# A change to a kernel

A Trainium2 kernel in Tile. Each change is traced through the code before it is run; then its result is given, and at the end why.

## The inputs

From the reference program:

~~~python
D_MODEL = 1024
BATCH = 1
SEQ = 1024
DEPTH = 1
DEC_BATCH = 8
DEC_SEQ = 4
PAST_LEN = 8192
PAGE_SIZE = 128
D_A = D_MODEL
HEAD_A = 64
N_HEADS_A = D_A // HEAD_A
DECAY_LORA = 64
ICLR_LORA = 64
GATE_LORA = 128
RWKV_COLS = 3 * D_A + DECAY_LORA + ICLR_LORA + GATE_LORA
GN_EPS = HEAD_A * 1e-5
D_LRU = D_MODEL
LRU_BLOCKS = 16
LRU_BS = D_LRU // LRU_BLOCKS
CONV_W = 4
LRU_C = 8.0
N_IN = RWKV_COLS + 2 * D_LRU + 2 * D_MODEL
D_FF = ((8 * D_MODEL // 3 + 255) // 256) * 256
ALPHA = (2.0 * DEPTH) ** 0.25
BETA = (8.0 * DEPTH) ** -0.25
LN_EPS = 1e-5
kernel_name = "rwkv7_rglru_gated_hybrid_step"
~~~

The reference program's inputs, by name, type and shape:

~~~text
x_prompt: float32 [1, 1024, 1024]
x_sample: float32 [8, 4, 1024]
state_shift: float32 [1, 8, 1024]
state_wkv: float32 [1, 8, 16, 64, 64]
state_conv: float32 [1, 8, 3, 1024]
state_lru: float32 [1, 8, 1024]
w_in: float32 [1, 1024, 7424]
tmix_mu: float32 [1, 3328]
w0: float32 [1, 1024]
w2_decay: float32 [1, 64, 1024]
a0: float32 [1, 1024]
a2_iclr: float32 [1, 64, 1024]
g2_gate: float32 [1, 128, 1024]
k_k: float32 [1, 1024]
k_a: float32 [1, 1024]
r_k: float32 [1, 16, 64]
lnx_g: float32 [1, 1024]
lnx_b: float32 [1, 1024]
conv_w: float32 [1, 4, 1024]
conv_b: float32 [1, 1024]
lru_wa: float32 [1, 16, 64, 64]
lru_ba: float32 [1, 16, 64]
lru_wi: float32 [1, 16, 64, 64]
lru_bi: float32 [1, 16, 64]
lru_lambda: float32 [1, 1024]
w_o: float32 [1, 1024, 1024]
ln1_g: float32 [1, 1024]
ln1_b: float32 [1, 1024]
w_ffn_gate: float32 [1, 1024, 2816]
w_ffn_up: float32 [1, 1024, 2816]
w_ffn_down: float32 [1, 2816, 1024]
ln2_g: float32 [1, 1024]
ln2_b: float32 [1, 1024]
~~~

## The kernel

This version passes the check below. Parts that the changes do not touch are left out, as marked.

~~~python
import math
from contextlib import ExitStack
import concourse.bass as bass
import concourse.tile as tile
from concourse import mybir
from concourse._compat import with_exitstack
F32 = mybir.dt.float32
F32R = mybir.dt.float32r
I32 = mybir.dt.int32
AF = mybir.ActivationFunctionType
OP = mybir.AluOpType
AX = mybir.AxisListType.X
PSUM = bass.MemoryType.PSUM
DRAM = bass.MemoryType.DRAM
ALPHA = 2.0 ** 0.25
GN_EPS = 64e-5
LN_EPS = 1e-5
DMA_OUT_IN = 7.0
DECAY_SCALE = -0.5 * math.exp(-0.5)
SH, SO, ZO, PO, W = 20, 28, 60, 64, 576
J_R, J_K, J_V, J_LW, J_LG, J_XB, J_GB, J_GA, J_GATEB = 0, 8, 16, 24, 25, 26, 34, 42, 50
(V_W0, V_A0, V_KK, V_KA, V_RK, V_LXG, V_LXB, V_CW0, V_CW1, V_CW2, V_CW3, V_CB, V_BA, V_BI,
 V_LAM, V_L1G, V_L1B) = range(17)
(D_W0H, D_A0H, D_KKH, D_NKK, D_KAH, D_KAQ, D_BAH, D_BIH, D_SP4, D_NSP4) = range(10)
C_ID, C_MP, C_SCAN, C_MS, C_MX, C_MB, C_SEL, C_BONES, C_N = 0, 128, 256, 768, 832, 896, 904, 906, 1034
class Free:
    def __init__(self, tiles):
        self.free = list(tiles)
    def get(self):
        return self.free.pop(0)
    def put(self, *ts):
        self.free.extend(ts)
class Task:
    def __init__(self, gen, prio, ready):
        self.gen, self.prio, self.ready = gen, prio, ready
        self.base = ready
        self.pe = 0.0
class Ticker:
    BACKLOG = 1.0
    def __init__(self):
        self.tasks = []
        self.t = {"PE": 0.0, "ACT": 0.0, "DVE": 0.0}
        self.main = self.cur = Task(None, 0, 0.0)
        self.flags = set()
    def op(self, e, cost):
        c = self.cur
        at = max(self.t[e], c.base, 0.0 if e == "PE" else c.pe)
        if c is self.main and e != "PE":
            at = max(at, self.t["PE"])
        self.t[e] = at + cost
        if e == "PE":
            c.pe = self.t[e] + 0.1
        c.ready = max(c.ready, self.t[e] + 0.08)
    def add(self, gen, prio=1):
        self.tasks.append(Task(gen, prio, self.t["PE"]))
        self.tasks.sort(key=lambda x: x.prio)
    def tick(self):
        ran = False
        prev = self.cur
        for task in list(self.tasks):
            now = self.t["PE"]
            if task.ready > now + 0.1:
                continue
            if task.prio > 0 and max(self.t["ACT"], self.t["DVE"]) > now + self.BACKLOG:
                continue
            self.cur = task
            task.base = task.ready
            task.pe = 0.0
            ran = True
            try:
                d = next(task.gen)
# ... lines 72 to 76 left out
    def idle(self):
        if not self.tick() and self.tasks:
            self.t["PE"] = max(self.t["PE"] + 0.1, min(x.ready for x in self.tasks))
        else:
            self.t["PE"] += 0.05
    def wait(self, *names):
        n = 0
        while not all(x in self.flags for x in names):
            self.idle()
            n += 1
            assert n < 100000, names
    def drain(self):
        n = 0
        while self.tasks:
            self.idle()
            n += 1
            assert n < 100000
@with_exitstack
def tile_hybrid_step(ctx: ExitStack, tc: tile.TileContext, I, O):
# ... lines 96 to 98 left out
    keep = ctx.enter_context(tc.tile_pool(name="keep", bufs=1))
    dram = ctx.enter_context(tc.tile_pool(name="dram", bufs=1, space=DRAM))
    psp = ctx.enter_context(tc.tile_pool(name="psp", bufs=1, space=PSUM))
    banks = [psp.tile([128, 512], F32, name=f"bank{i}") for i in range(8)]
    mgd = dram.tile([8, 128, 1056], F32, name="mgd")
    def size(ap):
        n = 1
        for d in ap.shape[1:]:
            n *= d
        return n
    def A(out, in_, func=AF.Copy, scale=1.0, bias=0.0):
        aps = (not isinstance(scale, float)) + (not isinstance(bias, float))
        tk.op("ACT", 0.093 * (1 + aps) + size(out) / 1200.0)
        return act.activation(out, in_, func, bias=bias, scale=scale)
    def dcost(out, fast=False):
        tk.op("DVE", 0.07 + size(out) / (1920.0 if fast else 960.0))
    def TT(out, a, b, op):
        dcost(out)
        return dve.tensor_tensor(out, a, b, op=op)
    def STT(out, a, s, b, op0, op1):
        dcost(out)
        return dve.scalar_tensor_tensor(out, a, s, b, op0=op0, op1=op1)
    def TS(out, a, s0, s1=None, op0=OP.mult, op1=None):
        dcost(out, True)
        if op1 is None:
            return dve.tensor_scalar(out, a, s0, None, op0=op0)
        return dve.tensor_scalar(out, a, s0, s1, op0=op0, op1=op1)
    def TC(out, a):
        dcost(out)
        return dve.tensor_copy(out, a)
    def RED(out, a):
        dcost(a)
        return dve.tensor_reduce(out, a, op=OP.add, axis=AX)
    def SCAN(out, a, b, init):
        dcost(out)
        return dve.tensor_tensor_scan(out, a, b, init, op0=OP.mult, op1=OP.add)
    def MM(out, lhsT, rhs, start, stop, **kw):
        m, n = lhsT.shape[1], size(rhs)
        tk.op("PE", max(n, 0.8 * m) / 2400.0 if lhsT.dtype == F32R else 4 * max(m, n) / 2400.0)
        return pe.matmul(out, lhsT, rhs, start=start, stop=stop, **kw)
    def TR(out, in_, idn):
        tk.op("PE", 0.107)
        return pe.transpose(out, in_, idn)
    tk = Ticker()
    tick, F = tk.tick, tk.flags
    cst = keep.tile([128, C_N], F32, name="cst")
    sp.dma_start(cst, I["cst"])
    ident = cst[:, C_ID:C_ID + 128]
    class Weights:
        def __init__(self, p, srcs, nraw=2, nsplit=2):
            self.srcs = srcs
            self.raw = [p.tile([128, 8, 128], F32, name=f"wraw{i}") for i in range(nraw)]
            self.h = [p.tile([128, 8, 128], F32R, name=f"wh{i}") for i in range(nsplit)]
            self.l = [p.tile([128, 8, 128], F32R, name=f"wl{i}") for i in range(nsplit)]
            self.nl = 0
            self.parts = 0
            self.fill(0)
        def fill(self, upto):
            while self.nl < len(self.srcs) and self.nl < upto + len(self.raw):
                src, nk = self.srcs[self.nl]
                pool.dma_start(self.raw[self.nl % len(self.raw)][:, :nk], src)
                self.nl += 1
        PARTS = 2
# ... lines 162 to 176 left out
        def get(self, j):
            while self.parts < self.PARTS * (j + 1):
                self.split_part()
            tk.t["PE"] = max(tk.t["PE"], self.ready)
            return self.h[j % len(self.h)], self.l[j % len(self.l)]
        def ahead(self, j, done):
            part = self.parts - self.PARTS * (j + 1)
            if part < self.PARTS and done >= (part + 0.5) / (self.PARTS + 1):
                self.split_part()
    with ExitStack() as zctx:
        zp = zctx.enter_context(tc.tile_pool(name="z", bufs=1))
        def T(name, shape, dt=F32):
            return zp.tile(shape, dt, name=name)
# ... lines 190 to 205 left out
        def load_x(p):
            src, c0 = (I["xA"], 0) if p == 0 else (I["xB"], 44)
            for k in range(8):
                t = temps.get()
                sp.dma_start(t[:, c0:556], src[:, k])
                A(xh[:, k, c0:556], t[:, c0:556])
                TT(xl[:, k, c0:556], t[:, c0:556], xh[:, k, c0:556].bitcast(F32), OP.subtract)
                temps.put(t)
# ... lines 214 to 240 left out
        def V(v, q):
            return vec[:, v, q:q + 1]
        def D(d, q):
            return dv[:, d, q:q + 1]
# ... lines 245 to 252 left out
        pp = T("pp", [128, 8 * 65 + 40])
        arm = T("arm", [128, 2, 8, 2, 2, 64])
        bk = T("bk", [128, 2, 8, 2, 64])
        rb = T("rb", [128, 2, 8, 64])
# ... lines 257 to 262 left out
        n2 = T("n2", [128, 32])
        sus = [T(f"su{i}", [128, 2, 2, 2, 64]) for i in range(3)]
        xss = [T(f"xs{i}", [128, 2, 64]) for i in range(1)]
        sps = [T(f"sp{i}", [128, 2, 64]) for i in range(1)]
# ... lines 267 to 285 left out
        scrN = dram.tile([68, 1024], F32, name="scrN")
        scrZ = dram.tile([68, 1024], F32, name="scrZ")
        scrT = dram.tile([64, 1024], F32, name="scrT")
        ssd = dram.tile([2, 2, 2, 8, 32], F32, name="ssd")
        sss = dram.tile([2, 2, 32], F32, name="sss")
# ... lines 291 to 303 left out
        G = Free([banks[0], banks[1]])
# ... lines 305 to 307 left out
        SLOT = 4
        def gemm_tile(idx, p, j, consume):
            wh, wl = wst.get(idx)
            rw = j < 26
            pieces = ((0 if rw else 8, 300), (300, 556)) if p == 0 else ((44, 556),)
            slot = SLOT if p == 0 else 3
            for pi, (c0, c1) in enumerate(pieces):
                ps = G.get()
                n = 0
                for k in range(8):
                    for a, b in ((wh, xh), (wh, xl), (wl, xh)):
                        MM(ps[:, :c1 - c0], a[:, k], b[:, k, c0:c1], start=n == 0, stop=n == 23)
                        n += 1
                        if n % slot == 0:
                            wst.ahead(idx, (24 * pi + n) / (24 * len(pieces)))
                            tick()
                consume(c0 + SH, c1 + SH, ps, pi == len(pieces) - 1)
# ... lines 325 to 346 left out
        def evac(dst, func=AF.Copy, scale=1.0, done=None):
            def f(t0, t1, ps, last):
                A(dst[:, t0:t1], ps[:, :t1 - t0], func, scale=scale)
                if last and done:
                    done()
            return f
        def span(p):
            return slice(SO if p == 0 else PO, W)
        def pieces(p):
            return ((SO, 320), (320, W)) if p == 0 else ((PO, W),)
        def bg_mm(p, lhsT, rhs, use):
            for t0, t1 in pieces(p):
                while not Bk.free:
                    yield
                ps = Bk.get()
                MM(ps[:lhsT.shape[1], :t1 - t0], lhsT, rhs[:, t0:t1], start=True, stop=True)
                yield
                use(t0, t1, ps)
                Bk.put(ps)
            yield
        def get_temp():
            while not temps.free:
                yield
            return temps.get()
        def wkv(u):
            p, pr = units[u]
            sl = span(p)
            la, vz = las[u % 2], vzs[u % 2]
            while u > 0 and (u - 1, "p2") not in F:
                yield
            for i in range(2):
# ... lines 378 to 407 left out
                if i == 0:
                    while u > 0 and not ((u - 1, "chain") in F and (u - 1, "samp") in F and (u - 1, "fin") in F):
                        yield
                A(pc[:, i], ppp[:, :, 64])
# ... lines 412 to 428 left out
                    nb = 68 if p == 0 else 64
                    sp.dma_start(n2[0:64], ssd.rearrange("h f i c t -> (h f i c) t"))
                    if p == 0:
                        sp.dma_start(n2[64:68], sss.rearrange("i h t -> (i h) t"))
                STT(t1[:, sl], k[:, sl], D(D_KKH, q), t1[:, sl], OP.mult, OP.mult)
                yield
                for h in range(2):
                    s = slice(64 * h, 64 * h + 64)
                    STT(bk[s, i, :, h, :], t4[s, PO:W].rearrange(ch, t=64), 1.0,
                        t1[s, PO:W].rearrange(ch, t=64), OP.add, OP.mult)
                    STT(arm[s, i, :, h, 0, :], k[s, PO:W].rearrange(ch, t=64), D(D_NKK, q)[s],
                        ppp[s, :, 0:64], OP.mult, OP.mult)
                    TT(arm[s, i, :, h, 1, :], r[s, PO:W].rearrange(ch, t=64), ppp[s, :, 1:65], OP.mult)
                    yield
                if p == 0:
                    STT(bks[:, i, 0], t4[:, SO:ZO], 1.0, t1[:, SO:ZO], OP.add, OP.mult)
                    STT(ars[:, i, 0], k[:, SO:ZO], D(D_NKK, q), pps[:, 0:32], OP.mult, OP.mult)
                    TT(ars[:, i, 1], r[:, SO:ZO], pps[:, 8:40], OP.mult)
                temps.put(t1, t4, t5, t6)
                yield
            F.add((u, "ew"))
            TS(n2[0:nb], n2[0:nb], 1e-24, None, op0=OP.max)
            tk.op("DVE", 0.3)
            dve.reciprocal(n2[0:nb], n2[0:nb])
            for i in range(2):
                for h in range(2):
                    for cg in range(2):
                        while not Bk.free:
                            yield
                        ps = Bk.get()
                        pv = ps.rearrange("p (c t) -> p c t", t=128)
                        hb = slice(64 * h, 64 * h + 64)
                        ho = slice(64 - 64 * h, 128 - 64 * h)
                        for c in range(4):
                            MM(pv[:, c], bk[hb, i, 4 * cg + c].rearrange("p a t -> p (a t)"),
                                      arm[hb, i, 4 * cg + c, h].rearrange("p a t -> p (a t)"),
                                      start=True, stop=True)
                        yield
                        cs = slice(4 * cg, 4 * cg + 4)
                        A(nz[hb, i, cs], pv[hb, :, 0:64])
                        TT(arm[ho, i, cs, h].rearrange("p c a t -> p c (a t)"), pv[ho],
                           maskP[ho, None, :].to_broadcast([64, 4, 128]), OP.mult)
                        TT(rb[hb, i, cs], pv[hb, :, 64:128],
                           maskP[hb, None, 64:128].to_broadcast([64, 4, 64]), OP.mult)
                        Bk.put(ps)
            if p == 0:
                while not Bk.free:
                    yield
                ps = Bk.get()
                for i in range(2):
                    for h in range(2):
                        hb = slice(64 * h, 64 * h + 64)
                        MM(ps[hb, 64 * i:64 * i + 64], bks[hb, i].rearrange("p a t -> p (a t)"),
                                  ars[hb, i].rearrange("p a t -> p (a t)"), start=True, stop=True)
                yield
                TT(scs, ps[:, 0:128].rearrange("p (i t) -> p i t", i=2),
                   maskS[:, None, :].to_broadcast([128, 2, 64]), OP.mult)
                Bk.put(ps)
            blk = "(g c) (s t) -> g s c t"
            vN = scrN[0:64].rearrange(blk, g=4, t=32)
            vZ = scrZ[0:64].rearrange(blk, g=4, t=32)
            vT = scrT.rearrange(blk, g=4, t=32)
            def part(g):
                f = g % 2
                return nz[32 * g:32 * g + 32, :, :, 32 * f:32 * f + 32].rearrange("p i c t -> p (i c) t")
            for g in range(4):
                sp.dma_start(vN[g], part(g))
            if p == 0:
                for i in range(2):
                    for h in range(2):
                        sp.dma_start(scrN[64 + 2 * i + h].rearrange("(s t) -> s t", s=32),
                                     scs[64 * h:64 * h + 32, i, 0:32])
            sp.dma_start(bn[0:nb], scrN[0:nb].rearrange("c (s t) -> c s t", s=32))
            pool.memset(bt[0:nb], 0.0)
            pool.memset(bt[0:nb].rearrange("p t j -> p (t j)")[:, 0:1024:33], 1.0)
            for i in range(2):
                for h in range(2):
                    pool.memset(nz[64 * h + 32:64 * h + 64, i, :, 0:32], 0.0)
            yield DMA_OUT_IN
            TT(bn[0:nb], bn[0:nb], n2[0:nb, None, :].to_broadcast([nb, 32, 32]), OP.mult)
            for s in range(31):
                m = 31 - s
                tmp = btmp[0:nb, 0:m * (s + 1)].rearrange("p (t j) -> p t j", j=s + 1)
                TT(tmp, bn[0:nb, s, s + 1:32].rearrange("p (t o) -> p t o", o=1).to_broadcast([nb, m, s + 1]),
                   bt[0:nb, s:s + 1, 0:s + 1].to_broadcast([nb, m, s + 1]), OP.mult)
                TT(bt[0:nb, s + 1:32, 0:s + 1], bt[0:nb, s + 1:32, 0:s + 1], tmp, OP.add)
                if s % 2 == 1:
                    yield
            TT(bt[0:nb], bt[0:nb], n2[0:nb, None, :].to_broadcast([nb, 32, 32]), OP.mult)
            sp.dma_start(scrT, bt[0:64].rearrange("p t j -> p (t j)"))
            TC(bn[0:nb], bt[0:nb].rearrange("p t j -> p j t"))
            sp.dma_start(scrZ[0:nb], bn[0:nb].rearrange("p j t -> p (j t)"))
            for h in range(2):
                sp.dma_start(tdv[64 * h:64 * h + 32].rearrange("p i c t -> p (i c) t"), vT[2 * h])
            for g in (1, 3, 0, 2):
                sp.dma_start(part(g), vZ[g])
            if p == 0:
                for i in range(2):
                    for h in range(2):
                        sp.dma_start(zs[64 * h:64 * h + 32, i],
                                     scrZ[64 + 2 * i + h].rearrange("(s t) -> s t", s=32))
            yield DMA_OUT_IN
            while len(Bk.free) < 2:
                yield
            pa, pb = Bk.get(), Bk.get()
            for i in range(2):
                for c in range(8):
                    o = 32 * (8 * i + c)
                    for h in range(2):
                        a, b = slice(64 * h, 64 * h + 32), slice(64 * h + 32, 64 * h + 64)
                        MM(pa[b, o:o + 32], nz[a, i, c, 32:64], tdv[a, i, c], start=True, stop=True)
                    if c == 3:
                        yield
            yield
            for h in range(2):
                b = slice(64 * h + 32, 64 * h + 64)
                A(tdv[b].rearrange("p i c t -> p (i c t)"), pa[b])
            yield
            for i in range(2):
                for c in range(8):
                    o = 32 * (8 * i + c)
                    for h in range(2):
                        a, b = slice(64 * h, 64 * h + 32), slice(64 * h + 32, 64 * h + 64)
                        MM(pb[a, o:o + 32], tdv[b, i, c], nz[b, i, c, 32:64], start=True, stop=True)
                    if c == 3:
                        yield
            yield
            for h in range(2):
                a = slice(64 * h, 64 * h + 32)
                A(nz[a, :, :, 32:64].rearrange("p i c t -> p (i c) t"),
                  pb[a].rearrange("p (c t) -> p c t", t=32))
            Bk.put(pa, pb)
            if p == 0:
                tk.add(sample(u), 1)
            else:
                F.add((u, "samp"))
            while (u, "v") not in F:
                yield
            mv = bank_m.rearrange("p (x t) -> p x t", t=128)
            def ahead(c):
                if c >= 0:
                    for i in range(2):
                        TS(bkh[c % 2][:, i], bk[:, i, c], pc[:, i, c:c + 1], None, op0=OP.mult)
                m = 128 if c < 7 else 64
                for i in range(2):
                    TR(mv[0:m, i], vz[:, i, PO + 64 * c:PO + 64 * c + m], ident)
                if c >= 0:
                    for i in range(2):
                        TR(mv[:, 2 + i], bkh[c % 2][:, i].rearrange("p a t -> p (a t)"), ident)
            def ahead_evac(c):
                if c >= 0:
                    A(sus[c % 3][0:64, :, :, 1, :],
                      mv[0:64, 0:2, None, 64:128].to_broadcast([64, 2, 2, 64]))
                if c < 7:
                    A(sus[(c + 1) % 3][64:128, :, :, 0, :],
                      mv[64:128, 0:2, None, 0:64].to_broadcast([64, 2, 2, 64]))
                if c >= 0:
                    A(bkt[c % 2], mv[:, 2:4])
            ahead(-1)
            yield
            ahead_evac(-1)
            for h in range(2):
                hb = slice(64 * h, 64 * h + 64)
                if p == 0:
                    dve.memset(sus[0][hb, :, 0, h, :], 0.0)
                else:
                    A(sus[0][hb, :, 0, h, :], sst[hb, 2 * pr:2 * pr + 2])
            ahead(0)
            yield
            ahead_evac(0)
            yv = bank_y.rearrange("p (s i h v) -> p s i h v", s=2, i=2, h=2)
            cx = bank_c[:, 0:128].rearrange("p (i v) -> p i v", i=2)
            cu = bank_c[:, 128:256].rearrange("p (i v) -> p i v", i=2)
            cs_ = bank_c[:, 256:512].rearrange("p (i h v) -> p i h v", i=2, h=2)
            xs, spt = xss[0], sps[0]
            def rbu(c, h):
                hb = slice(64 * h, 64 * h + 64)
                par = slice(64 * (c % 2), 64 * (c % 2) + 64)
                for i in range(2):
                    MM(yv[par, (c // 2) % 2, i, h], rb[hb, i, c], sus[c % 3][hb, i, 1, h],
                              start=False, stop=True, skip_group_check=True)
            def y_done(c):
                rbu(c, 1)
                if c % 4 == 3:
                    while not ybs.free:
                        yield
                    yb = ybs.get()
                    A(yb, bank_y.rearrange("p (g v) -> p g v", v=64))
                    tk.add(finish(u, c // 4, yb), 2)
            for c in range(8):
                su, sn = sus[c % 3], sus[(c + 1) % 3]
                par = slice(64 * (c % 2), 64 * (c % 2) + 64)
                slot = (c // 2) % 2
                for h in range(2):
                    hb = slice(64 * h, 64 * h + 64)
                    for i in range(2):
                        MM(cx[hb, i], arm[:, i, c, h, 0], su[:, i, 0, h], start=True, stop=True)
                A(xs, cx)
                if c:
                    yield from y_done(c - 1)
                for i in range(2):
                    for h in range(2):
                        MM(yv[par, slot, i, h], arm[:, i, c, h, 1], su[:, i, 0, h],
                                  start=c % 4 < 2 and i == 0 and h == 0, stop=False, skip_group_check=True)
                for h in range(2):
                    hb = slice(64 * h, 64 * h + 64)
                    TT(spt[hb], su[hb, :, 0, h], pc[hb, :, c:c + 1].to_broadcast([64, 2, 64]), OP.mult)
                yield
                for h in range(2):
                    hb = slice(64 * h, 64 * h + 64)
                    for i in range(2):
                        MM(cu[hb, i], nz[hb, i, c], xs[hb, i], start=True, stop=True)
                A(su[0:64, :, 1, 0], cu[0:64])
                TC(su[64:128, :, 1, 1], cu[64:128])
                yield
                rbu(c, 0)
                for i in range(2):
                    MM(cs_[:, i].rearrange("p h v -> p (h v)"), bkt[c % 2][:, i],
                              su[:, i, 1].rearrange("p h v -> p (h v)"), start=True, stop=True)
                for h in range(2):
                    hb = slice(64 * h, 64 * h + 64)
                    to = sn[hb, :, 0, h] if c < 7 else sst[hb, 2 * pr:2 * pr + 2]
                    TT(to, cs_[hb, :, h], spt[hb], OP.add)
                if c < 7:
                    ahead(c + 1)
                yield
                if c < 7:
                    ahead_evac(c + 1)
                yield
            TR(bank_c[0:64, 0:128], sst[:, 2 * pr], ident)
            yield from y_done(7)
            if p == 1:
                for i in range(2):
                    pool.dma_start(O["wkv_p"][2 * pr + i], sst[:, 2 * pr + i])
            F.add((u, "chain"))
        def group_norm(y, ng):
            g3 = gss.get()
            s, v, t = [g3[:, x, 0:ng] for x in range(3)]
            bc = [128, ng, 64]
            RED(s, y)
            TS(s, s, 1.0 / 64, None, op0=OP.mult)
            TT(y, y, s.rearrange("p (g o) -> p g o", o=1).to_broadcast(bc), OP.subtract)
            sq = yield from get_temp()
            sqv = sq[:, 0:64 * ng].rearrange("p (g v) -> p g v", v=64)
            A(sqv, y, AF.Square)
            yield
            RED(v, sqv)
            temps.put(sq)
            TS(v, v, 1.0 / 64, GN_EPS, op0=OP.mult, op1=OP.add)
            TS(s.bitcast(I32), v.bitcast(I32), 1, None, op0=OP.logical_shift_right)
            TS(s.bitcast(I32), s.bitcast(I32), -1.0, float(0x5F3759DF), op0=OP.mult, op1=OP.add)
            for _ in range(3):
                TT(t, s, s, OP.mult)
                TT(t, t, v, OP.mult)
                TS(t, t, -0.5, 1.5, op0=OP.mult, op1=OP.add)
                TT(s, s, t, OP.mult)
            TT(y, y, s.rearrange("p (g o) -> p g o", o=1).to_broadcast(bc), OP.mult)
            gss.put(g3)
            yield
        def gate_out(u, y1, c0, n):
            p, pr = units[u]
            la, vz, sg = las[u % 2], vzs[u % 2], sgs[p]
            cs = slice(c0, c0 + n)
            while not Bk.free:
                yield
            pbo = Bk.get()
            bo = pbo[:, 0:2 * n].rearrange("p (i t) -> p i t", i=2)
            for i in range(2):
                MM(bo[:, i], bones, rkk[:, i, cs], start=True, stop=True)
            yield
            tb = yield from get_temp()
            bv = tb[:, 0:2 * n].rearrange("p (i t) -> p i t", i=2)
            TT(bv, bo, vz[:, :, cs], OP.mult)
            TT(y1, y1, bv, OP.add)
            temps.put(tb)
            for i in range(2):
                MM(bo[:, i], la[:, i, 1], sg[:, cs], start=True, stop=True)
            yield
            TT(y1, y1, bo, OP.mult)
            Bk.put(pbo)
            while (u, "p2") not in F:
                yield
            STT(y1, ta[:, :, cs], 1.0, y1, OP.add, OP.mult)
            TT(y1, y1, ge[:, :, cs], OP.add)
            o = 1024 if c0 == SO else 512 * p + c0 - PO
            for i in range(2):
                pool.dma_start(mgd[2 * pr + i, :, o:o + n], y1[:, i])
            yield
        def finish(u, cg, yb):
            p, pr = units[u]
            yield from group_norm(yb, 8)
            while not (Bk.free and y1s.free):
                yield
            ps, y1 = Bk.get(), y1s.get()
            yv = yb.rearrange("p (s i h) v -> p s i (h v)", s=2, i=2)
            pv = ps.rearrange("p (i s t) -> p i s t", i=2, s=2)
            for i in range(2):
                for s in range(2):
                    TR(pv[:, i, s], yv[:, s, i], ident)
            yield
            for i in range(2):
                q = 2 * pr + i
                A(y1[:, i], ps[:, 256 * i:256 * i + 256], AF.Identity, V(V_LXG, q), V(V_LXB, q))
            Bk.put(ps)
            ybs.put(yb)
            yield from gate_out(u, y1, PO + 256 * cg, 256)
            y1s.put(y1)
            if cg == 1:
                while p == 0 and (u, "samp") not in F:
                    yield
                F.add((u, "fin"))
        def sample(u):
            p, pr = units[u]
            vz = vzs[u % 2]
            while (u, "v") not in F:
                yield
            while not Bk.free:
                yield
            ps = Bk.get()
            ax = yield from get_temp()
            arx = ax[:, 0:512].rearrange("p (b t) -> p b t", b=8)
            for i in range(2):
                TC(v4, vz[:, i, None, SO:ZO].to_broadcast([128, 4, 32]))
                TT(arx.rearrange("p b (s t) -> p b s t", t=8),
                   ars[:, i].rearrange("p a (s t) -> p (a s) t", t=8)[:, None].to_broadcast([128, 8, 8, 8]),
                   maskX.to_broadcast([128, 8, 8, 8]), OP.mult)
                TR(ps[:, 0:128], v4.rearrange("p a t -> p (a t)"), ident)
                TC(v4.rearrange("p (c a) t -> p c (a t)", c=2),
                   bks[:, i].rearrange("p a t -> p (a t)")[:, None, :].to_broadcast([128, 2, 64]))
                TR(ps[:, 128:256], v4.rearrange("p a t -> p (a t)"), ident)
                yield
                for h in range(2):
                    b = slice(64 * h + 32, 64 * h + 64)
                    A(uvs[b], ps[b, 64 * h:64 * h + 64])
                    hb = slice(64 * h, 64 * h + 64)
                    A(bkts[hb], ps[hb, 128 + 64 * h:192 + 64 * h])
                yield
                xy = ps[:, 256:320]
                for h in range(2):
                    hb = slice(64 * h, 64 * h + 64)
                    kb = slice(64 * h + 32, 64 * h + 64)
                    for b in range(8):
                        MM(xy[hb], arx[hb, b], s0t[hb, i, b], start=b == 0, stop=False,
                                  skip_group_check=True)
                    MM(xy[hb], scs[kb, i], uvs[kb], start=False, stop=False, skip_group_check=True)
                    yield
                A(xsm, xy)
                yield
                for h in range(2):
                    a = slice(64 * h, 64 * h + 32)
                    MM(ps[a, 320:384], zs[a, i], xsm[a], start=True, stop=True)
                yield
                for h in range(2):
                    a = slice(64 * h, 64 * h + 32)
                    A(uvs[a], ps[a, 320:384])
                yield
                for h in range(2):
                    a, b = slice(64 * h, 64 * h + 32), slice(64 * h + 32, 64 * h + 64)
                    MM(xy[b], scs[a, i, 32:64], uvs[a], start=False, stop=True, skip_group_check=True)
                TT(arx, uvs[:, None, :].to_broadcast([128, 8, 64]),
                   maskB.rearrange("p (b o) -> p b o", o=1).to_broadcast([128, 8, 64]), OP.mult)
                A(ysm[:, i], xy)
                yield
                while not Bk.free:
                    yield
                ps2 = Bk.get()
                for h in range(2):
                    hb = slice(64 * h, 64 * h + 64)
                    MM(ps2[hb], bkts[hb], arx[hb].rearrange("p b v -> p (b v)"), start=True, stop=True)
                yield
                TT(s0t[:, i], s0t[:, i], ps2.rearrange("p (b v) -> p b v", b=8), OP.add)
                TT(s0t[:, i], s0t[:, i], pcs[:, i].rearrange("p (b o) -> p b o", o=1).to_broadcast([128, 8, 64]), OP.mult)
                Bk.put(ps2)
                pool.dma_start(O["wkv_s"][2 * pr + i], s0t[:, i].rearrange("p b v -> p (b v)"))
                yield
            temps.put(ax)
            yield from group_norm(ysm, 2)
            while not y1s.free:
                yield
            y1 = y1s.get()
            for i in range(2):
                for h in range(2):
                    b = slice(64 * h + 32, 64 * h + 64)
                    MM(ps[64 * h:64 * h + 64, 32 * i:32 * i + 32], ysm[b, i], ident[b, b],
                              start=True, stop=True)
            yield
            yt = y1[:, :, 0:32]
            for i in range(2):
                q = 2 * pr + i
                A(yt[:, i], ps[:, 32 * i:32 * i + 32], AF.Identity, V(V_LXG, q), V(V_LXB, q))
            Bk.put(ps)
            yield from gate_out(u, yt, SO, 32)
            y1s.put(y1)
            F.add((u, "samp"))
        def lru(u, xps):
            p, pr = units[u]
            sl = span(p)
            while (u, "ew") not in F:
                yield
            av, mv, iv = [], [], []
            for i in range(2):
                q = 2 * pr + i
                xp = xps[i]
                ut = yield from get_temp()
                A(ut[:, sl], xp[:, sl], AF.Identity, V(V_CW3, q), V(V_CB, q))
                for j in range(3):
                    STT(ut[:, PO:W], xp[:, PO - 3 + j:W - 3 + j], V(V_CW0 + j, q), ut[:, PO:W], OP.mult, OP.add)
                    if p == 0:
                        o = SO - 24 + 8 * j
                        STT(ut[:, SO:ZO], xp[:, o:o + 32], V(V_CW0 + j, q), ut[:, SO:ZO], OP.mult, OP.add)
                if p == 0:
                    A(xcar[:, q], xp[:, W - 3:W])
                    pool.dma_start(O["conv_s"][:, q], xp[:, SO + 8:ZO])
                else:
                    pool.dma_start(O["conv_p"][:, q], xp[:, W - 3:W])
                temps.put(xp)
                yield
                t1 = yield from get_temp()
                yield from bg_mm(p, lw[:, i, 0], ut,
                                 lambda a, b, ps: A(t1[:, a:b], ps[:, :b - a], AF.Tanh, 0.5, D(D_BAH, q)))
                t5 = yield from get_temp()
                yield from bg_mm(p, lw[:, i, 1], ut,
                                 lambda a, b, ps: A(t5[:, a:b], ps[:, :b - a], AF.Tanh, 0.5, D(D_BIH, q)))
                t2 = yield from get_temp()
                A(t2[:, sl], t1[:, sl], AF.Exp, D(D_NSP4, q), D(D_NSP4, q))
                STT(t5[:, sl], t5[:, sl], 1.0, ut[:, sl], OP.add, OP.mult)
                yield
                A(t1[:, sl], t1[:, sl], AF.Tanh, D(D_SP4, q), D(D_SP4, q))
# ... lines 857 to 888 left out
        def gate_b(u, i, tb):
            p, pr = units[u]
            sl = span(p)
            while (u, "lru") not in F:
                yield
            STT(ge[:, i, sl], tb[:, sl], 1.0, ge[:, i, sl], OP.add, OP.mult)
            temps.put(tb)
            if i == 1:
                F.add((u, "p2"))
        def temp_wait():
            while not temps.free:
                tick()
            return temps.get()
        idx = 0
        for u, (p, pr) in enumerate(units):
# ... lines 904 to 909 left out
                def lw_done():
                    A(wa[0:64, span(p)], wa[0:64, span(p)], AF.Tanh)
                def lg_done():
                    A(sg[:, span(p)], sg[:, span(p)], AF.Tanh, 0.5)
                    TS(sg[:, span(p)], sg[:, span(p)], 0.5, 0.5, op0=OP.mult, op1=OP.add)
# ... lines 915 to 919 left out
            for j, dst in ((J_R, rz), (J_K, kz)):
                for i in range(2):
                    f = (lambda i=i: F.add((u, "rk", i))) if j == J_K else None
                    gemm_tile(idx, p, j + 2 * pr + i, rwkv_consume(p, j + 2 * pr + i, dst[:, i], f))
                    idx += 1
                    if j == J_K and i == 0:
                        tk.add(wkv(u), 0)
            vz = vzs[u % 2]
# ... lines 928 to 964 left out
    G = Free([banks[0], banks[1], banks[2]])
    TP = [banks[3], banks[4], banks[5], banks[6]]
    PIECES = ((0, 384), (384, 768), (768, 1056))
    with ExitStack() as fctx:
        fp = fctx.enter_context(tc.tile_pool(name="f", bufs=1))
        hh = fp.tile([128, 8, 1056], F32R, name="hh")
        hl = fp.tile([128, 8, 1056], F32R, name="hl")
        acc = fp.tile([128, 8, 1056], F32, name="acc")
        l1 = fp.tile([128, 2, 8], F32, name="l1")
        lng = fp.tile([128, 2, 1024], F32, name="lng")
        st = [fp.tile([128, 2, 6], F32, name=f"st{i}") for i in range(2)]
        ag = [fp.tile([128, 4], F32, name=f"ag{i}") for i in range(2)]
        sp.dma_start(l1, I["vecs"][:, V_L1G:V_L1B + 1])
        for n, nm in enumerate(("ln2_g", "ln2_b")):
            src = I[nm]
            sp.dma_start(lng[:, n], bass.AP(tensor=src.tensor, offset=src.offset, ap=[[0, 128], [1, 1024]]))
        def gemm_pieces(wh, wl, mh, ml, nk, pieces, consume, ahead=None):
            for x, pi in enumerate(pieces):
                c0, c1 = PIECES[pi]
                ps = G.get()
                n = 0
                for k in range(nk):
                    for a, b in ((wh, mh), (wh, ml), (wl, mh)):
                        MM(ps[:, :c1 - c0], a[:, k], b[:, k, c0:c1], start=n == 0, stop=n == 3 * nk - 1)
                        n += 1
                        if n % 4 == 0:
                            if ahead:
                                ahead((3 * nk * x + n) / (3 * nk * len(pieces)))
                            tick()
                consume(pi, c0, c1, ps)
                G.put(ps)
        def blocks(pi):
            c0, c1 = PIECES[pi]
            return [(b, min(b + 128, c1)) for b in range(c0, c1, 128)]
        nstat = [0]
        def stats(pa, pb, m):
            n = nstat[0] % 2
            nstat[0] += 1
            for x, ps in enumerate((pa, pb)):
                dve.bn_stats(st[n][0:m, x], ps[0:m])
            a = ag[n]
            dve.bn_aggr(a[0:m, 0:2], st[n][0:m])
            TS(a[0:m, 2:3], a[0:m, 1:2], LN_EPS, None, op0=OP.add)
            A(a[0:m, 2:3], a[0:m, 2:3], AF.Sqrt)
            dve.reciprocal(a[0:m, 3:4], a[0:m, 2:3])
            return a
        with ExitStack() as octx:
            op_ = octx.enter_context(tc.tile_pool(name="o", bufs=1))
            woh = op_.tile([128, 8, 8, 128], F32R, name="woh")
            wol = op_.tile([128, 8, 8, 128], F32R, name="wol")
            wraw = [op_.tile([128, 8, 128], F32, name=f"woraw{i}") for i in range(2)]
# ... lines 1016 to 1020 left out
            xts = [op_.tile([128, 384], F32, name=f"xt{i}") for i in range(2)]
            yns = [op_.tile([128, 1024], F32, name=f"yn{i}") for i in range(2)]
# ... lines 1023 to 1061 left out
                    def cons(pi, c0, c1, ps, j=j):
                        xt = xts[j % 2]
                        sp.dma_start(xt[:, 0:c1 - c0], I["xT"][j, :, c0:c1])
                        STT(acc[:, j, c0:c1], xt[:, 0:c1 - c0], ALPHA, ps[:, :c1 - c0], OP.mult, OP.add)
# ... lines 1066 to 1068 left out
        with ExitStack() as hctx:
            hp = hctx.enter_context(tc.tile_pool(name="hid", bufs=1))
            SPL = (6, 6, 5, 5)
# ... lines 1072 to 1082 left out
            uh = hp.tile([128, 6, 1056], F32R, name="uh")
            ul = hp.tile([128, 6, 1056], F32R, name="ul")
            sg2 = hp.tile([128, 1056], F32, name="sg2")
            hts = [hp.tile([128, 384], F32, name=f"ht{i}") for i in range(2)]
            outs = [hp.tile([128, 1024], F32, name=f"out{i}") for i in range(2)]
# ... lines 1088 to 1105 left out
            for s, n in enumerate(SPL):
                for t in range(n):
                    def c_gate(pi, c0, c1, ps):
                        A(sg2[:, c0:c1], ps[:, :c1 - c0], AF.Silu)
                    def c_up(pi, c0, c1, ps, t=t):
                        ht = hts[pi % 2][:, 0:c1 - c0]
                        TT(ht, sg2[:, c0:c1], ps[:, :c1 - c0], OP.mult)
                        A(uh[:, t, c0:c1], ht)
                        TT(ul[:, t, c0:c1], ht, uh[:, t, c0:c1].bitcast(F32), OP.subtract)
                    for c in (c_gate, c_up):
                        wh, wl = wst.get(idx)
                        gemm_pieces(wh, wl, hh, hl, 8, (0, 1, 2), c, lambda d: wst.ahead(idx, d))
                        idx += 1
                last = s == len(SPL) - 1
                for pis in (((0,), (1,), (2,)) if last else ((0, 1, 2),)):
                    for j in range(8):
                        def c_down(pi, c0, c1, ps, j=j):
                            TT(acc[:, j, c0:c1], acc[:, j, c0:c1], ps[:, :c1 - c0], OP.add)
                        wh, wl = wst.get(idx)
                        gemm_pieces(wh, wl, uh, ul, n, pis, c_down, lambda d: wst.ahead(idx, d))
                        idx += 1
                    if last:
# ... lines 1128 to 1143 left out
    same = (s % 8) == (t % 8)
# ... lines 1145 to 1191 left out
_OUTS = {"y": (1056, 1024), "shift": (9, 1024), "wkv_p": (8, 128, 64), "conv_p": (128, 8, 3), "lru_p": (128, 8),
# ... lines 1193 to 1206 left out
def kernel(**inputs):
    import concourse.bacc as bacc
    from concourse.bass_utils import run_bass_kernel_spmd
    nc = bacc.Bacc("TRN2", target_bir_lowering=False, num_devices=1)
    arrays, I, O = {}, {}, {}
    for name, a in _layout(inputs).items():
        arrays[f"in_{name}"] = a
        I[name] = nc.dram_tensor(f"in_{name}", a.shape, mybir.dt.from_np(a.dtype), kind="ExternalInput").ap()
    for name, shape in _OUTS.items():
        O[name] = nc.dram_tensor(f"out_{name}", shape, F32, kind="ExternalOutput").ap()
# ... lines 1217 to 1221 left out
~~~

## The check

Each version is built for the chip and then run in the instruction-level simulator with its race detector on. The run must end, and the outputs must be finite and agree with the reference within bounds. A version can fail by a data race, a semaphore race, a deadlock, NaN or inf, wrong values, a read of memory that it has not written, or a refusal by the build. The simulator fills memory that was never written with NaN and refuses most reads of bytes that still belong to an earlier tile. Tile gives a tile its slot at its first write; tiles of one tag take their slots in the order in which the code first writes them, while other ready work may be reordered; a deadlock over slots is found when the kernel is built. The race detector takes semaphore waits and drains, with what follows from them, as order. Queue order serves between TensorE's matmuls and transposes, except in the row-tile case below; on another engine it does not order a compute instruction's write after an earlier compute instruction's read, whatever the distance. It also counts as data races, when nothing orders them, two engines on one PSUM bank and 32-partition quadrant, reads included; two matmuls from different row tiles of one tiling mode into one bank and quadrant; and two Pool instructions in which different Q7 cores both read or both write the same 16 partitions, the cores being counted from each operand's start partition. A wait on an engine's compute instruction covers its earlier compute instructions. Most reads of SBUF or PSUM bytes last written under another tensor's name are refused, padding included.

## Change 1, to the kernel above

~~~diff
--- before.py
+++ after.py
@@ -626,10 +626,8 @@
                 A(xs, cx)
                 if c:
                     yield from y_done(c - 1)
-                for i in range(2):
-                    for h in range(2):
-                        MM(yv[par, slot, i, h], arm[:, i, c, h, 1], su[:, i, 0, h],
-                                  start=c % 4 < 2 and i == 0 and h == 0, stop=False, skip_group_check=True)
+                if c < 7:
+                    ahead(c + 1)
                 for h in range(2):
                     hb = slice(64 * h, 64 * h + 64)
                     TT(spt[hb], su[hb, :, 0, h], pc[hb, :, c:c + 1].to_broadcast([64, 2, 64]), OP.mult)
@@ -640,6 +638,12 @@
                         MM(cu[hb, i], nz[hb, i, c], xs[hb, i], start=True, stop=True)
                 A(su[0:64, :, 1, 0], cu[0:64])
                 TC(su[64:128, :, 1, 1], cu[64:128])
+                for i in range(2):
+                    for h in range(2):
+                        MM(yv[par, slot, i, h], arm[:, i, c, h, 1], su[:, i, 0, h],
+                                  start=c % 4 < 2 and i == 0 and h == 0, stop=False, skip_group_check=True)
+                if c < 7:
+                    ahead_evac(c + 1)
                 yield
                 rbu(c, 0)
                 for i in range(2):
@@ -649,11 +653,6 @@
                     hb = slice(64 * h, 64 * h + 64)
                     to = sn[hb, :, 0, h] if c < 7 else sst[hb, 2 * pr:2 * pr + 2]
                     TT(to, cs_[hb, :, h], spt[hb], OP.add)
-                if c < 7:
-                    ahead(c + 1)
-                yield
-                if c < 7:
-                    ahead_evac(c + 1)
                 yield
             TR(bank_c[0:64, 0:128], sst[:, 2 * pr], ident)
             yield from y_done(7)
~~~

### Trace

1. Hunks, in diff order.
   - Hunk 1 takes the four `yv` matmuls (bank_y, `arm`, `su[:, i, 0, h]`) out of the slot after `y_done(c - 1)`. It puts `ahead(c + 1)` there (bank_m, `bkh[(c+1)%2]`, `vz`, `bk`, `pc`).
   - Hunk 2 puts the `yv` matmuls after the evacuation of `cu`, then `ahead_evac(c + 1)` (`sus` buffers, `bkt[(c+1)%2]`), before the second yield.
   - Hunk 3 drops the late `ahead`, its yield and the late `ahead_evac`. No tile, shape or tag changes.

2. Does the early `ahead(c + 1)` overwrite bank_m before its reader? At c=0 the prologue has already issued `ahead_evac(0)`. At c=3, `ahead(4)` writes `mv` after `ahead_evac(3)+1`, that is `ahead_evac(4)`, is due.
   Correction: `ahead_evac(3)` ran in trip 2, and `ahead(4)` with `ahead_evac(4)` both run in trip 3. So bank_m alternates fill and empty. At c=6, `m` is 64 and `ahead_evac(7)` reads only `mv[0:64, 0:2]` and `mv[:, 2:4]`, all written. At c=7 both guards skip. One yield separates fill from empty, as before.

3. Does `ahead_evac(c + 1)` destroy live `sus` data? It writes `[0:64, :, :, 1, :]` of buffer (c+1)%3 and `[64:128, :, :, 0, :]` of buffer (c+2)%3.
   - c=0: buffers 1 and 2; the current `su` is 0.
   - c=3: buffers 1 and 2; `su` is 0. Buffer 2 served chunk 2, whose last reader `rbu(2, 1)` ran in `y_done(2)`, earlier in trip 3.
   - c=6: buffer 1 only, since 7 < 7 is false.

   The state write `sn[hb, :, 0, h]` covers `[0:64, :, 0, 0]` and `[64:128, :, 0, 1]`, disjoint from the V halves. Swapping the two writes therefore changes nothing. The V half for h=0 of chunk c+1 was written one trip earlier.

4. Is `bkt` or `bkh` early? In trip c, `cs_` reads `bkt[c % 2]`, and the moved evacuation writes `bkt[(c + 1) % 2]`, last read by `cs_` in trip c-1. `bkh` alternates the same way. `pc[:, i, c:c + 1]` and `bk` stay until `(u, "chain")`, which closes this.

5. Do the moved `yv` matmuls still see the right operands? They read `su[:, i, 0, h]`. The two instructions now ahead of them write `su[0:64, :, 1, 0]` and `su[64:128, :, 1, 1]`, index 1 of the third dimension. No overlap.

6. Accumulation in bank_y. `start` is true at c=0,1,4,5 for i=h=0. With M=64 it clears two quadrants: 0–1 for even c, 2–3 for odd c. Trip 4 calls `y_done(3)`, whose `A(yb, bank_y...)` copies the bank, before the c=4 matmuls. Within a trip `rbu(c, 0)` still follows, and `rbu(c, 1)` falls in trip c+1. In trip 1 the start clears quadrants 2–3, not chunk 0's. Chunks 2 and 3 use slot 1 with cleared bits and overwrite. Sums are kept.

7. A wait went with the removed place. Previously `A(su[0:64, :, 1, 0], cu[0:64])` waited on `cu` matmuls later than `yv`, so `rbu(c, 0)` followed `yv` by semaphore. Now only the queue orders them. Does that count as a race? `yv` contracts 128 rows and `rbu(c, 0)` rows 0–63: different tiling modes, overlapping rows. The named race needs different row tiles of one mode, and the Trainium skill's TensorE page says MATMULs start and complete in program order. Closed.

8. `rbu(c, 0)` (rows 0–63) and `rbu(c, 1)` (rows 64–127) do share mode, bank and quadrants. Between them lie `cs_`, the DVE `TT(to, ...)` waiting on `cs_`, and `cx` of c+1 waiting on `sn`. That wait covers the earlier `rbu(c, 0)`. For c=7, `TR(bank_c[0:64, 0:128], sst...)` waits likewise. The chain holds in written order. If the scheduler issued `rbu(c, 1)` ahead of `cx`, it would fail; fewer transposes and one yield less now fill that gap, so this stays a possibility.

9. Bank conflicts across engines: bank_m, bank_c and bank_y accesses are all traced in dependency order, and Tile serializes same-bank pairs. All moved operands keep their engines and memories.

10. One yield fewer shifts the other tasks. `Bk`, `temps`, `ybs` and `y1s` gets are guarded by loops. `gss.get()` is not, and its size is left out; `tick` is partly left out too. No cyclic wait appears in the printed lines.

11. Forecast: a pass. The riskiest access is the early `ahead_evac(c + 1)` into the ring of three `sus`, closed by `rbu(c-1, 1)` running earlier in the trip and by the disjoint halves. The remaining doubt is a reordered `rbu(c, 1)`, a row-tile race.

Verdict before the run: it passes the check (chance of passing: 77 in 100).

### Result

The version passed the check.

## Why change 1 passed

A near version failed with a data race:

~~~text
PsumBankConflict: PSUM bank conflict (core 0): PE WRITE(bank7_72) and the earlier PE WRITE(bank7_72) both use PSUM bank 7, partitions 0-31, and nothing orders them: the earlier instruction is PE instruction #1262 and engine PE is only synchronized with PE instructions through #1260. PSUM collision: two Tensor Engine matmuls from different row tiles (stationary operands at SBUF partitions 0 and 64, tiling mode 64x64) write the same PSUM bank quadrant (partitions 0-63 and 0-63) without ordering. The PE array runs different row tiles of one tiling mode concurrently; on trn2 this is NRT error 1004 (PSUM_COLLISION) at 4 or more fp32 columns per matmul and silently wrong sums at 1-2 columns.
[cut]
~~~

From that version to this one:

~~~diff
--- before.py
+++ after.py
@@ -646,8 +646,8 @@
                     ahead_evac(c + 1)
                 yield
+                rbu(c, 0)
                 for i in range(2):
                     MM(cs_[:, i].rearrange("p h v -> p (h v)"), bkt[c % 2][:, i],
                               su[:, i, 1].rearrange("p h v -> p (h v)"), start=True, stop=True)
-                rbu(c, 0)
                 for h in range(2):
                     hb = slice(64 * h, 64 * h + 64)
~~~

The easiest place to break was the pair `rbu(c, 0)` and `rbu(c, 1)`: stationary rows 0–63 and 64–127, both 64x64, both into `yv[par, ...]` of one bank. The deciding rule, in the message and on the Trainium skill's PSUM page, is that different row tiles of one mode may not write one bank and quadrant unordered.

What keeps it right is `rbu(c, 0)` standing before the `cs_` matmuls. `TT(to, cs_[hb, :, h], ...)` waits on `cs_`, which covers the earlier `rbu(c, 0)`. The next trip's `cx` reads `sn` and waits on that `TT`; only then does `y_done(c)` issue `rbu(c, 1)`. For c=7 the transpose of `sst` waits the same way.

The near version put `rbu(c, 0)` after `cs_`, outside that wait. Its message fits: PE is synchronized through #1260, likely the last `cs_` matmul, while the earlier write is #1262, likely the second `rbu(c, 0)` matmul.

Before this change a second chain existed for c<7: `ahead(c + 1)` followed `rbu(c, 0)`, and the next `cx` waited on `ahead_evac(c + 1)`. The change moves both earlier, so the place before `cs_` now carries the order alone. That the old placement would have tolerated the swap is not run.

On a chip. No chip run of this version is shown, and a pass in the simulator leaves that open.

The trace in hindsight. Step 8 decided it: it named the pair and the chain `cs_`, `TT(to, ...)`, `cx`. It missed that the change removed a second chain through `ahead_evac(c + 1)`.

Step 6, "`rbu(c, 1)` falls in trip c+1", is false for c=7: `y_done(7)` runs after the loop. Step 10, "`Bk`, `temps`, `ybs` and `y1s` gets are guarded by loops", is false for `load_x`, which calls `temps.get()` bare. Step 2's slip about c=3 was corrected there.

Step 10 rested on left-out lines. The pass settles, for this build in the simulator, the doubt in step 8 about a reordered `rbu(c, 1)` and step 10's doubt about `gss.get()`. This version has neither fault there.

To carry over. When matmuls or transposes are moved within a chain, check for each pair of different row tiles of one mode on one PSUM bank and quadrant that between them TensorE either drains or waits, itself or through another engine's instruction that it waits on, for a TensorE instruction issued no earlier than the first of the pair.
